# A change to a kernel

A Trainium2 kernel in raw Bass. Each change is traced through the code before it is run; then its result is given, and at the end why.

## The inputs

From the reference program:

~~~python
D_MODEL = 1024
BATCH = 1
SEQ = 256
DEPTH = 1
DEC_BATCH = 8
DEC_SEQ = 1
PAST_LEN = 1024
PAGE_SIZE = 128
POOL_WINDOWS = (2, 4, 8, 16)
N_POOL_GROUPS = len(POOL_WINDOWS)
POOL_GROUP_DIM = D_MODEL // 8
D_POOL = N_POOL_GROUPS * POOL_GROUP_DIM
POOL_STATE_LEN = max(POOL_WINDOWS) - 1
HEAD_DIM = 64
N_HEADS = D_MODEL // 128
D_ATT = N_HEADS * HEAD_DIM
Q_BLOCK = 128
FORGET_BIAS_INIT = 3.0
N_BRANCHES = 2
D_IN = D_POOL + 3 * D_ATT + N_HEADS + N_BRANCHES * D_MODEL
N_EXPERT_GROUPS = 4
EXPERTS_PER_GROUP = 8
N_EXPERTS = N_EXPERT_GROUPS * EXPERTS_PER_GROUP
TOP_K_IN_GROUP = 2
D_EXPERT = D_MODEL // 2
RMS_EPS = 1e-6
kernel_name = 'hybrid_pool_fox_hmoe_step'
~~~

The reference program's inputs, by name, type and shape:

~~~text
x_prompt: float32 [1, 256, 1024]
x_sample: float32 [8, 1, 1024]
cache_k: float32 [1, 80, 128, 8, 64]
cache_v: float32 [1, 80, 128, 8, 64]
cache_logf: float32 [1, 80, 128, 8]
state_pool: float32 [1, 8, 15, 512]
page_table: int32 [8, 8]
norm_mix: float32 [1, 1024]
w_in: float32 [1, 1024, 4104]
b_forget: float32 [1, 8]
w_pool: float32 [1, 4, 128, 128]
pool_scale: float32 [1, 512]
w_up_pool: float32 [1, 512, 1024]
w_up_att: float32 [1, 512, 1024]
w_out: float32 [1, 1024, 1024]
norm_ffn: float32 [1, 1024]
w_router_group: float32 [1, 1024, 4]
b_router_group: float32 [1, 4]
w_router_expert: float32 [1, 4, 1024, 8]
b_router_expert: float32 [1, 4, 8]
w_gate: float32 [1, 32, 1024, 512]
w_up: float32 [1, 32, 1024, 512]
w_down: float32 [1, 32, 512, 1024]
norm_final: float32 [1024]
~~~

## The kernel

This version passes the check below. Parts that the changes do not touch are left out, as marked.

~~~python
import numpy as np
import concourse.bass as bass
from concourse import mybir
from contextlib import ExitStack
F32 = mybir.dt.float32
I32 = mybir.dt.int32
ALU = mybir.AluOpType
ACT = mybir.ActivationFunctionType
AX = mybir.AxisListType
P = 128
D = 1024
DK = D // P
SEQ = 256
PB = SEQ // P
NS = 8
TOK = SEQ + NS
TPAD = SEQ + 32
HEADS, HD = 8, 64
DC = HEADS * HD
CC = DC // P
PAGES = 8
# ... lines 22 to 24 left out
WINDOWS = (2, 4, 8, 16)
PLEN = 15
PAD = 16
F2 = 64 + 8
GROUPS, PER_GROUP = 4, 8
EXPERTS = GROUPS * PER_GROUP
FE = 512
FC = FE // P
EPS = 1e-6
QSCALE = HD ** -0.5
BIG = 1e30
C_U, C_Q, C_K, C_V = 0, 1, 2, 3
# ... lines 37 to 40 left out
CAP = 32
RANKS = 288
MAXOVER = 2 * TOK // CAP
QUART = D // 4
SROW = SEQ + 4 * CAP
SLOT = 4096
RING = 9
# ... lines 48 to 52 left out
def constants():
# ... lines 54 to 57 left out
    sum8 = np.zeros((P, F2))
# ... lines 59 to 69 left out
    late = {
# ... lines 71 to 74 left out
        "block": np.tile(np.arange(1, 9) * float(CAP), (P, 1)),
# ... lines 76 to 95 left out
def columns(parts):
    at, out = 0, {}
# ... lines 98 to 101 left out
def build(nc, t):
    early, late, poolc, _ = constants()
    (ce, ne), (cl, nl), (cp, np_), (cm, nm) = columns(early), columns(late), columns(poolc), columns(moe_constants())
    ctx = ExitStack()
    with ctx:
        def sb(name, shape, dt=F32):
            return ctx.enter_context(nc.sbuf_tensor(name, shape, dt))
        def sem(name):
            return ctx.enter_context(nc.semaphore(name))
        ring = sb("ring", [P, RING * SLOT + P])
        x9 = sb("x9", [P, SLOT])
        slot = [ring[:, n * SLOT:(n + 1) * SLOT] for n in range(RING)] + [x9[:]]
# ... lines 114 to 125 left out
        cpa = end8[:, 1952 + 2 * DC:1952 + 2 * DC + np_]
        C = {n: cpa[:, a:b].rearrange("p (g n) -> p g n", g=CC) for n, (a, b) in cp.items()}
# ... lines 128 to 136 stand in the diff
        E = {n: cea[:, a:b] for n, (a, b) in ce.items()}
        L = {n: cla[:, a:b] for n, (a, b) in cl.items()}
        ident = E["ident"]
        nmix = sb("nmix", [P, DK])
        nffn = sb("nffn", [P, DK])
        ones = sb("ones", [P, P])[:]
        wf = sb("wf", [P, DK, 32])
        blocks = sb("blocks", [P, 256])
        wr = sb("wr", [P, DK, EXPERTS + GROUPS])
        br = blocks[:, 0:EXPERTS + GROUPS]
# ... lines 147 to 153 left out
        part = sb("part", [P, DC])
        rootB = part[:, 0:TOK]
        stat = sb("stat", [P, 32])
# ... lines 157 to 163 stand in the diff
        NFRONT = 7150
        front = sb("front", [P, NFRONT])
        at = [0]
# ... lines 167 to 197 left out
        f_ln = mk[0:F2, 0:TOK]
        sums = carve(NS * HEADS).rearrange("p (b n) -> p b n", b=NS)
        dens, pnew = m1, scs[:, :, PAGES]
# ... lines 201 to 212 stand in the diff
        hE = carve(P).rearrange("p (c g s) -> p c g s", c=2, g=2)
        hLast = xg[:, 0:P].rearrange("p (c g s) -> p c g s", c=2, g=2)
# ... lines 215 to 231 left out
        lg = temp(3 * 36).rearrange("p (b n) -> p b n", b=3)
# ... lines 233 to 243 left out
        psum = ctx.enter_context(nc.psum_tensor("bank", [P, 8 * 512], F32))
        bank = [psum[:, i * 512:(i + 1) * 512] for i in range(8)]
# ... lines 246 to 251 stand in the diff
        taken = [sem(f"bank{i}_taken") for i in range(8)]
# ... lines 253 to 282 left out
        last_step, where, before = [-1] * FRONT, {}, {}
# ... lines 284 to 303 left out
        turn, fills, big = {}, [0] * 8, [0]
        def assign(b, *label):
            if b is None:
                b = (BIG0, BIG1)[big[0] % 2]
# ... lines 308 to 314 stand in the diff
                assign({CC * C_Q + 2: SCORES, CC * C_Q + 3: TR}.get(a), "proj", a // CC, a % CC)
# ... lines 316 to 339 left out
            elif step in ("scores", "pT"):
                for f in range(2):
                    assign((PAIR if step == "scores" else PAIRT)[f], step, a, f)
# ... lines 343 to 357 stand in the diff
            sem(n) for n in ("x_sample_in", "x_prompt_in", "early_consts_in", "late_consts_in", "norm_mix_in", "forget_weights_in",
                             "page_index_in", "pool_weights_in", "router_in", "norm_final_in", "page_forgets_in"))
        out_tok, out_pool, out_y = sem("prompt_rows_written"), sem("outputs_written_by_pool"), sem("y_written")
# ... lines 361 to 369 stand in the diff
        s_xTs, in_bf = sem("x_sample_transposed"), sem("forget_bias_in")
        s_sqd, s_xT, s_rB, s_rootB, s_hT, s_diag, s_pif, s_pi, s_zero = (sem(n) for n in (
            "second_block_squared", "x_transposed", "roots_spread", "roots_spread_copied", "hT_ready", "roots_on_diagonal",
            "page_numbers_ready", "page_numbers_spread", "windows_padded"))
        s_prod2, s_pooled, s_spool, l_pool = (sem(n) for n in (
# ... lines 375 to 380 left out
        s_rmax, s_exp, s_probs, s_merge = sem("row_max_ready"), sem("prompt_exp_ready"), sem("probs_ready"), sem("branches_merged")
        s_gsh, s_gex, s_tsh, s_tex = (sem(n) for n in ("group_logits_shifted", "group_exp_ready", "top_logits_shifted", "top_exp_ready"))
        s_rr, s_slots, s_lst, s_blk, s_wr = (sem(n) for n in (
# ... lines 384 to 405 left out
        ident8 = ident[0:NS, 0:NS]
        BLOCKS = ((2, NS), (0, P), (1, P))
        BLOCKS_AT = 6
        def count_full(*label):
            b, n = turn[label]
            return filled[b], n + 1
        def count_taken(*label):
            b, n = turn[label]
            return taken[b], n + 1
# ... lines 415 to 421 stand in the diff
            if item[0] == "V" and item[1] % 4 != 3:
                return s_vused, 3 * (item[1] // 4) + item[1] % 4 + 1
            return count_full(*last_use[item])
        def wait_loaded(eng, *item):
            eng.wait_ge((s_pages if item[0] in "KV" else s_slot)[where[item]], loaded[item])
            return slot[where[item]]
# ... lines 428 to 440 left out
        block = ctx.enter_context(nc.Block())
        @block.sync
        def _(sp):
# ... lines 444 to 465 left out
            for n, q in enumerate(FREED):
                if q < FRONT:
                    sp.wait_ge(*count_used([i for i in STREAM if where[i] == q][-1]))
                elif q == 6:
                    sp.wait_ge(*count_full("pv", CC - 1))
                    sp.wait_ge(out_tok, 16 * 3)
                elif q == 7:
                    sp.wait_ge(*count_full("merge", DK - 1))
                elif q == 8:
# ... lines 475 to 481 stand in the diff
                sp.wait_ge(s_gu if m < 2 else s_dn, e + 1)
# ... lines 483 to 520 left out
        def _(pool):
            g = nc.gpsimd
            links = [0]
            def link(ins):
                links[0] += 1
                ins.then_inc(l_pool, 1)
                pool.wait_ge(l_pool, links[0])
            for tile in (uP, winA, winB):
                ins = g.memset(tile[:, :, 0:PAD], 0.0)
# ... lines 530 to 591 left out
        def _(act):
# ... lines 593 to 599 left out
            def full(*label):
                act.wait_ge(*count_full(*label))
                return bank[turn[label][0]]
            links = [0]
            def link(ins):
                links[0] += 1
                ins.then_inc(l_act, 1)
                act.wait_ge(l_act, links[0])
            squared = [0]
            def mean_square(b, n, out):
                if squared[0]:
# ... lines 611 to 625 stand in the diff
            act.wait_ge(s_pad, 2)
            s.activation(warm, eps, ACT.Sqrt)
            for b, n in ((0, P), (2, NS)):
                act.wait_ge(*((in_xs, 16) if b == 2 else (in_xp, 16)))
                mean_square(b, n, sqout)
            act.wait_ge(s_sqd, 1)
# ... lines 632 to 637 stand in the diff
                act.dma_start(state[0:NS * PLEN, :], t["state_pool"][0].rearrange("b j n -> (b j) n")).then_inc(in_pool, 16)
# ... lines 639 to 641 left out
            def router_loads():
                act.dma_start(nffn[:], t["norm_ffn"][0].rearrange("(p k) -> p k", p=P)).then_inc(in_route, 16)
                for g in range(GROUPS):
                    act.dma_start(wr[:, :, g * PER_GROUP:(g + 1) * PER_GROUP], t["w_router_expert"][0, g].rearrange("(k p) e -> p k e", p=P)).then_inc(in_route, 16)
                act.dma_start(wr[:, :, EXPERTS:], t["w_router_group"][0].rearrange("(k p) g -> p k g", p=P)).then_inc(in_route, 16)
# ... lines 647 to 652 stand in the diff
                    scale = QSCALE if a == C_Q else 1.0
                    src = full("proj", a, n)
# ... lines 655 to 659 left out
                elif step == "nat":
                    if a in (C_Q, C_V):
                        rows = slice(0, NS if a == C_Q else 4 * NS)
# ... lines 663 to 720 left out
                elif step == "pv":
                    s.copy(attT[:, a, 0:SEQ], full("pv", a)[:, 0:SEQ]).then_inc(taken[TR], 1)
                elif step == "out":
                    act.wait_ge(s_merge, DK)
                    act.wait_ge(out_pool, 16 * 6)
# ... lines 726 to 755 stand in the diff
                    s.activation(warm, eps, ACT.Exp)
# ... lines 757 to 778 left out
            act.wait_ge(s_pad, 8)
            act.wait_ge(s_smp, n_later + EXPERTS)
            s.activation(sqend[:, 0:QUART], bank[SACC][:, 0:QUART], ACT.Square, scale=D ** -0.5, accum_out=rowsq[:, 2]).then_inc(s_sq, 1)
            act.wait_ge(s_comb, n_later + EXPERTS)
            for half in range(2):
# ... lines 784 to 794 stand in the diff
            for q in range(2, 4):
                act.dma_start(y_s[q], yq[q * CAP:q * CAP + NS]).then_inc(out_ys, 16)
        @block.vector
        def _(dve):
            v = nc.vector
            links = [0]
            def link(ins):
                links[0] += 1
                ins.then_inc(l_dve, 1)
                dve.wait_ge(l_dve, links[0])
            def full(*label):
                dve.wait_ge(*count_full(*label))
                return bank[turn[label][0]]
            v.memset(eps, EPS).then_inc(s_pad, 1)
            v.memset(rowsq[:], 1.0).then_inc(s_pad, 1)
            v.memset(ones, 1.0).then_inc(s_pad, 1)
# ... lines 811 to 817 stand in the diff
                dve.wait_ge(s_rt, count)
                link(v.tensor_scalar(a, a, EPS, -0.5, ALU.add, ALU.mult))
                link(v.reciprocal(r, r))
# ... lines 821 to 829 stand in the diff
            dve.wait_ge(in_ce, 16)
            v.tensor_scalar(ridx[:], bank[SUM][:, 0:NS], float(RUNS), E["row"], ALU.mult, ALU.add).then_inc(s_ridx, 1)
            dve.wait_ge(in_xp, 16)
            dve.wait_ge(s_pad, 2)
            v.scalar_tensor_tensor(sqout2, x[:, 1], 1.0 / D, x[:, 1], ALU.mult, ALU.mult, accum_out=rowsq[:, 1]).then_inc(s_sqd, 1)
# ... lines 835 to 837 left out
            for b, n in BLOCKS:
                ins = v.tensor_scalar(diag[0:n, b, 0:n], ident[0:n, 0:n], root[0:n, b], None, ALU.mult)
# ... lines 840 to 844 left out
            dve.wait_ge(s_rootB, 1)
            v.tensor_tensor(hT[:, :, SEQ:TOK], hT[:, :, SEQ:TOK], rootB[:, SEQ:TOK].unsqueeze(1).to_broadcast([P, DK, NS]), ALU.mult).then_inc(s_hT, 1)
            for k in range(DK):
# ... lines 848 to 856 stand in the diff
                        dve.wait_ge(in_bf, 16 * 2)
                        v.tensor_scalar(f_z, full("fsum")[0:F2, 0:TOK], bf[:, 0:1], None, ALU.add).then_inc(s_fz, 1)
                        dve.wait_ge(s_fz, 1)
                        v.tensor_scalar(f_min, f_z, 0.0, None, ALU.min).then_inc(taken[CHAIN], 1)
# ... lines 861 to 896 left out
                    elif step == "sprod":
                        dve.wait_ge(*count_taken("proj", C_K, CC - 1))
                        link(v.memset(prod, 0.0))
                        for f in range(2):
                            r = slice(HD * f, HD * f + HD)
                            ins = v.tensor_tensor(prod[r, f], sT[r, C_Q], sT[r, C_K], ALU.mult)
# ... lines 903 to 906 left out
                    elif step == "pool":
                        src = full("pool")
                        for n in range(CC):
                            ins = v.scalar_tensor_tensor(pooledT[:, n, SEQ:TOK], sT[:, C_U, n], 1.0 / WINDOWS[n] - 1.0, src[:, n * NS:(n + 1) * NS], ALU.mult, ALU.add)
# ... lines 911 to 930 left out
                    elif step == "dsums":
                        dve.wait_ge(s_pex, 1)
                        v.tensor_reduce(sums, pvals.rearrange("p b j h -> p b h j"), AX.X, ALU.add).then_inc(s_psm, 1)
                        for f in range(2):
                            r = slice(HD * f, HD * f + HD)
                            ins = v.tensor_tensor(prod[r, 0], sT[r, C_V], pnew.rearrange("p b (c f) -> p f c b", f=2)[r, f], ALU.mult)
                        link(ins)
                        link(v.tensor_tensor(dens, full("den")[:, 0:NS * HEADS].rearrange("p (b n) -> p b n", b=NS), pnew, ALU.add))
                        for f in range(2):
                            r = slice(HD * f, HD * f + HD)
                            ins = v.reciprocal(prod[r, 1], dens.rearrange("p b (c f) -> p f c b", f=2)[r, f])
# ... lines 942 to 945 left out
                        link(v.tensor_tensor(prod[:, 0, :, four], full("datt", a)[:, 0:4 * CC].rearrange("p (c b) -> p c b", c=CC), prod[:, 0, :, four], ALU.add))
# ... lines 947 to 967 left out
                    elif step == "up":
                        dve.wait_ge(*count_taken("gate", a))
                        v.scalar_tensor_tensor(gates[:, a], gates[:, a], 1.0, full("up", a)[:, 0:TOK], ALU.add, ALU.mult).then_inc(taken[turn["up", a][0]], 1)
                    elif step == "merge":
                        dve.wait_ge(*count_taken("gate", DK + a))
                        dve.wait_ge(*count_taken("up", a))
                        v.scalar_tensor_tensor(gates[:, DK + a], gates[:, DK + a], 1.0, full("merge", a)[:, 0:TOK], ALU.add, ALU.mult).then_inc(taken[turn["merge", a][0]], 1)
# ... lines 975 to 1014 stand in the diff
                link(v.tensor_reduce(top, values, AX.X, ALU.max))
# ... lines 1016 to 1025 left out
            def turned(n, first=False):
                dve.wait_ge(s_xt, n + 1)
                for c in range(2):
                    ins = v.tensor_tensor(xgT[:, c], bank[GATHER][:, c * P:(c + 1) * P].rearrange("p (g s) -> p g s", g=4),
                                          nq[:, c].unsqueeze(2).to_broadcast([P, 4, CAP]), ALU.mult)
                    if first and c == 0:
                        ins.then_inc(s_xgE, 1)
# ... lines 1033 to 1039 stand in the diff
                by_group = r_oh.unsqueeze(3).to_broadcast([P, 3, GROUPS, PER_GROUP])
                link(v.tensor_tensor(ra.rearrange("p b (g e) -> p b g e", g=GROUPS), lg[:, :, 0:EXPERTS].rearrange("p b (g e) -> p b g e", g=GROUPS), by_group, ALU.mult))
# ... lines 1042 to 1055 left out
                v.scalar_tensor_tensor(rankp, full("ranks")[:, 0:96].rearrange("p (b n) -> p b n", b=3), 1.0, rr, ALU.add, ALU.mult).then_inc(taken[BIG0], 1)
# ... lines 1057 to 1085 left out
                link(v.tensor_scalar(over, cs, L["part"], None, ALU.is_le))
# ... lines 1087 to 1102 left out
            def rows(n, i, b=TDOWN):
# ... lines 1104 to 1131 left out
            def later_block(r):
# ... lines 1133 to 1143 left out
                turned(r + EXPERTS)
                gate_up(r + EXPERTS)
# ... lines 1146 to 1152 stand in the diff
            dve.wait_ge(s_comb, n_later + EXPERTS)
            ysq = yst.rearrange("p b (q n) -> p q b n", q=4)
# ... lines 1155 to 1169 stand in the diff
            v.scalar_tensor_tensor(yq, bank[SACC][:, 0:QUART], root[:, 2], normq, ALU.mult, ALU.mult).then_inc(s_fin, 1)
        @block.tensor
        def _(pe):
            m = nc.tensor
            def free(*label):
                b, n = turn[label]
# ... lines 1176 to 1202 stand in the diff
                    for g in range(4):
                        last = m.matmul(bank[GATHER][CAP * g:CAP * (g + 1), 0:QUART], sel[0:n, i, b], h2[0:n, b, g * QUART:(g + 1) * QUART],
# ... lines 1205 to 1230 left out
            def combine(n, i):
# ... lines 1232 to 1237 left out
                for b in range(PB):
                    for g in range(4):
                        rows = slice(CAP * g, CAP * (g + 1))
                        last = m.matmul(acc[:, g, b], back[rows, i, b * P:(b + 1) * P], ysb[rows, i], start=False, stop=False, skip_group_check=True)
                last.then_inc(s_comb, 1)
            def keep_warm(b, n):
                m.matmul(bank[b][:, 0:n * P], ident, ident.unsqueeze(1).to_broadcast([P, n, P]), start=True, stop=True, skip_group_check=True)
# ... lines 1245 to 1273 left out
            pe.wait_ge(s_pad, 3)
            pe.wait_ge(s_diag, 1)
# ... lines 1276 to 1283 stand in the diff
                    a, n = a // CC, a % CC
                    if a == C_Q:
                        if n == 0:
                            w = wait_loaded(pe, "w", 1).rearrange("p (k n) -> p k n", k=DK // 2)
                            for c in range(CC):
                                out = free("proj", C_Q, c)
                                if c > 1:
                                    pe.wait_ge(s_hT, 2 * c + 3)
                                for k in range(4):
# ... lines 1293 to 1298 stand in the diff
                        for k in range(4, DK):
                            last = m.matmul(out[:, 0:TOK], w[:, k - 4, n * P:(n + 1) * P], hT[:, k, 0:TOK], start=False, stop=k == DK - 1)
                        last.then_inc(filled[turn["proj", C_Q, n][0]], 1)
# ... lines 1302 to 1310 left out
                elif step == "nat":
                    pe.wait_ge(*count_taken("proj", a, CC - 1))
                    if a in (C_Q, C_V):
                        out = free("natS", a)
                        for n in range(CC):
                            rows, src = (NS, sT[:, C_Q, n]) if a == C_Q else (4 * NS, sT_all[:, n])
# ... lines 1317 to 1438 left out
                elif step in ("up", "merge"):
# ... lines 1440 to 1443 left out
                    if a == 0 and step == "merge":
                        pe.wait_ge(*count_taken("datt", 1))
                        pe.wait_ge(*count_taken("pv", CC - 1))
                    src = mixedT if step == "up" else attT
                    for k in range(CC):
                        last = m.matmul(out[:, 0:TOK], w[:, k, a * P:(a + 1) * P], src[:, k], start=k == 0, stop=k == CC - 1)
# ... lines 1450 to 1500 stand in the diff
                    out = free("ranks")
                    pe.wait_ge(s_rr, 1)
                    m.matmul(out[:, 0:3 * EXPERTS], L["earlier"], rr.rearrange("p b n -> p (b n)"), start=True, stop=False, skip_group_check=True)
                    m.matmul(out[:, EXPERTS:3 * EXPERTS], ones, rr[:, 0].unsqueeze(1).to_broadcast([P, 2, EXPERTS]), start=False, stop=False, skip_group_check=True)
# ... lines 1505 to 1511 stand in the diff
                    keep_warm(PART, 2)
# ... lines 1513 to 1579 left out
            def later_block(r):
# ... lines 1581 to 1593 left out
                pe.wait_ge(s_slot[later_home[2]], 16 * r + (later_base[2] + 16))
# ... lines 1595 to 1601 stand in the diff
        "w_pool", "pool_scale", "w_up_pool", "w_up_att", "w_out", "norm_ffn", "w_router_group", "b_router_group",
# ... lines 1603 to 1621 left out
~~~

## The check

Each version is built for the chip and then run in the instruction-level simulator with its race detector on. The run must end, and the outputs must be finite and agree with the reference within bounds. A version can fail by a data race, a semaphore race, a deadlock, NaN or inf, wrong values, a read of memory that it has not written, or a refusal by the build. The simulator fills memory that was never written with NaN and refuses most reads of bytes that still belong to an earlier tile. The race detector takes semaphore waits and drains, with what follows from them, as order. Queue order serves between TensorE's matmuls and transposes, except in the row-tile case below; on another engine it does not order a compute instruction's write after an earlier compute instruction's read, whatever the distance. It also counts as data races, when nothing orders them, two engines on one PSUM bank and 32-partition quadrant, reads included; two matmuls from different row tiles of one tiling mode into one bank and quadrant; and two Pool instructions in which different Q7 cores both read or both write the same 16 partitions, the cores being counted from each operand's start partition. A wait on an engine's compute instruction covers its earlier compute instructions. Most reads of SBUF or PSUM bytes last written under another tensor's name are refused, padding included.

## Change 1, to the kernel above

~~~diff
--- before.py
+++ after.py
@@ -128,9 +128,11 @@
         lfT = end8[:, 3 * D + 96:3 * D + 608].rearrange("p (b i h) -> p b i h", b=NS, i=RLEN)
         lfC = end8[:, 3 * D + 608:3 * D + 1120].rearrange("p (b i h) -> p b i h", b=NS, i=RLEN)
         gates = end8[:, 0:NT * TOK].rearrange("p (n t) -> p n t", n=NT)
-        x = x9[:, 0:3 * D].rearrange("p (b n) -> p b n", b=3)
+        x = slot[6][:, 0:3 * D].rearrange("p (b n) -> p b n", b=3)
+        xT = x9[:, 0:DK * TPAD].rearrange("p (k n) -> p k n", k=DK)
         samp, unew = x9[:, 3 * D:3 * D + DC], x9[:, 3 * D + DC:4 * D]
-        sqmoe = x9[:, 3 * D:4 * D]
+        sqsum = x9[:, 3 * D:3 * D + TPAD]
+        sqc = x9[:, 3 * D + TPAD:3 * D + 3 * TPAD].rearrange("p (i n) -> p i n", i=2)
         hT = sb("hT", [P, DK, TPAD])
         cea = sb("cea", [P, ne])
         cla = sb("cla", [P, nl])
@@ -157,7 +159,7 @@
         hmax, hsum, hinv = (stat[:, i:i + 4].rearrange("p (f b) -> p f b", f=2) for i in (0, 4, 8))
         nmax = stat[0:NS * HEADS, 12:13]
         rs4 = stat[:, 16:20].rearrange("p (b h) -> p b h", b=PB)
-        eps, warm, halfsq, halfroot = stat[:, 20:21], stat[:, 21:22], stat[:, 22:24], stat[:, 24:25]
+        eps, warm, halfroot = stat[:, 20:21], stat[:, 21:22], stat[:, 22:25].unsqueeze(2)
         rowsq = sb("rowsq", [P, 3, 1])
         root = sb("root", [P, 3, 1])
         rowt = sb("rowt", [P, 3, 1])
@@ -201,12 +203,11 @@
         spread_p = front[:, 0:NS * PAGES * 32 + 24]
         pvals = front[:, 0:NS * PAGES * 32].rearrange("p (b j w) -> p b j w", b=NS, j=PAGES)[:, :, :, 24:]
         sqout = mixedT.rearrange("p c n -> p (c n)")[:, 0:D]
-        sqout2 = slot[6][:, 0:D]
+        sqout2 = x9[:, 3 * D:4 * D]
         h2 = carve(3 * D, 0).rearrange("p (b n) -> p b n", b=3)
         xg = carve(QUART)
         xgT = carve(QUART).rearrange("p (c g s) -> p c g s", c=2, g=4)
         sel = carve(2 * 3 * CAP).rearrange("p (i b n) -> p i b n", i=2, b=3)
-        xT1 = front[:, at[0]:at[0] + D].rearrange("p (k t) -> p k t", k=DK)
         back = carve(2 * SROW).rearrange("p (i n) -> p i n", i=2)
         gu = carve(QUART)
         sg = carve(P).rearrange("p (c g s) -> p c g s", c=2, g=2)
@@ -246,6 +247,7 @@
         BIG0, BIG1, PART, SUM, QB, CHAIN, SCORES, TR = range(8)
         PAIR, PAIRT = (SCORES, QB), (TR, SUM)
         XBANK = (BIG0, BIG1, SCORES, TR)
+        RAWX = (PART, SUM, QB, CHAIN)
         GATHER, GATEUP, TDOWN, SACC, ACC = BIG0, PART, SUM, BIG1, QB
         acc = psum[:, ACC * 512:(ACC + 4) * 512].rearrange("p (q b n) -> p q b n", q=4, b=2)
         filled = [sem(f"bank{i}_filled") for i in range(8)]
@@ -308,7 +310,6 @@
                 big[0] += 1
             turn[label] = (b, fills[b])
             fills[b] += 1
-        TPOSE = [(CHAIN, 2, range(DK)), (BIG0, 0, range(4)), (QB, 0, range(4, 8)), (BIG1, 1, range(4)), (SCORES, 1, range(4, 6)), (BIG0, 1, range(6, 8))]
         rows_of = (P, P, NS)
         for step, a in PLAN:
             if step == "proj":
@@ -343,15 +344,11 @@
             elif step == "pv":
                 assign(TR, "pv", a)
             elif step == "out":
-                for half in range(2):
-                    assign((PART, QB)[half], "opart", half), assign(SUM, "osum", half)
-                for i in range(4):
-                    assign((BIG0, BIG1, SCORES, TR)[i], "out", i)
-            elif step == "norm":
-                for i, (b, _, _) in enumerate(TPOSE):
-                    assign(b, "hT", i)
+                for c in range(DK):
+                    assign((BIG0, BIG1)[c % 2], "out", c)
+                assign(PART, "logits"), assign(BIG0, "rows", 0), assign(SUM, "rows", 1)
             elif step == "route":
-                assign(PART, "logits"), assign(SUM, "logits0"), assign(BIG0, "ranks"), assign(PART, "tables")
+                assign(BIG0, "ranks"), assign(PART, "tables")
         s_slot = [sem(f"slot{i}_loaded") for i in range(NSLOT)]
         s_pages = [sem(f"slot{i}_pages_loaded") for i in range(FRONT)]
         in_xs, in_xp, in_ce, in_cl, in_nm, in_wf, in_pidx, in_pool, in_route, in_nf, in_lfp = (
@@ -361,9 +358,10 @@
         l_dve = sem("dve_link")
         s_rt, s_half, s_prod, s_smp = (sem(n) for n in ("square_roots_ready", "first_half_squared", "half_products_ready", "sample_rows_combined"))
         out_ys = sem("y_sample_written")
-        s_hsum, s_h2 = sem("half_squares_summed"), sem("second_rows_normalised")
+        s_h2, s_xsq, s_xsum, s_nat = (sem(n) for n in ("rows_normalised", "chunk_squared", "chunk_squares_added", "residual_rows_turned"))
+        s_x2, s_xraw, s_sums, s_roots = (sem(n) for n in ("raw_x_transposed", "raw_x_copied", "square_sums_copied", "roots_ready"))
         s_fin2, s_rsum = sem("second_block_ready"), sem("row_squares_summed")
-        s_sq, l_act, s_h, s_pad = sem("mean_squares_ready"), sem("act_link"), sem("rows_normalised"), sem("pads_set")
+        s_sq, l_act, s_pad = sem("mean_squares_ready"), sem("act_link"), sem("pads_set")
         s_fz, s_fexp, s_fw, s_fln, s_lf, s_lfd = (sem(n) for n in (
             "forget_logits_ready", "forget_exp", "forget_exp_plus_one", "forget_ln", "log_forget_ready", "page_forgets_summed"))
         s_ridx = sem("run_index_ready")
@@ -415,7 +413,7 @@
         last_use = {("w", i): ("proj", WHO[i][1], CC - 1) for i in range(4)}
         last_use.update({("g", n): ("gate", GPS * n + GPS - 1) for n in range(4)})
         last_use.update({("V", b): ("dpv", b // 4) for b in range(NS)})
-        last_use.update({("up", 0): ("up", DK - 1), ("up", 1): ("merge", DK - 1), ("out", 0): ("out", PB - 1), ("out", 1): ("out", 2 * PB - 1)})
+        last_use.update({("up", 0): ("up", DK - 1), ("up", 1): ("merge", DK - 1), ("out", 0): ("out", DK // 2 - 1), ("out", 1): ("out", DK - 1)})
         def count_used(item):
             if item[0] == "K":
                 return s_kused, 4 * item[1] + 4
@@ -475,7 +473,6 @@
                     sp.wait_ge(s_merge, DK)
                 else:
                     sp.wait_ge(s_inj, 1)
-                    sp.wait_ge(s_h2, 1)
                 load_matrix(sp, *ORDER[n], q)
             def slot_used(n):
                 e, m = ORDER[n - NSLOT]
@@ -611,15 +608,6 @@
                     act.wait_ge(s_sq, squared[0])
                 squared[0] += 1
                 s.activation(out[0:n, :], x[0:n, b, :], ACT.Square, scale=D ** -0.5, accum_out=rowsq[0:n, b]).then_inc(s_sq, 1)
-            def half_square(half):
-                act.wait_ge(*count_taken("out", PB * half + 1))
-                act.wait_ge(s_sq, squared[0])
-                squared[0] += 1
-                s.activation(sqmoe[:, 0:512], x[:, 1, half * 512:(half + 1) * 512], ACT.Square, scale=D ** -0.5, accum_out=halfsq[:, half:half + 1]).then_inc(s_sq, 1)
-            def turned_rows(i, n):
-                if i in (1, 2):
-                    act.wait_ge(*count_full("out", PB))
-                return full("hT", i)[:, 0:n * P].rearrange("p (k t) -> p k t", k=n)
             def square_root(blocks, count):
                 act.wait_ge(s_sq, count)
                 s.activation(root[:, blocks], rowsq[:, blocks], ACT.Sqrt, bias=eps).then_inc(s_rt, 1)
@@ -632,6 +620,9 @@
             square_root(slice(0, 3), 2)
             act.wait_ge(s_rB, 1)
             s.copy(rootB, bank[CHAIN][:, 0:TOK]).then_inc(s_rootB, 1)
+            for i in range(DK // 2):
+                act.wait_ge(s_x2, i + 1)
+                s.copy(xT[:, 2 * i:2 * i + 2, 0:SEQ], bank[RAWX[i]].rearrange("p (k n) -> p k n", k=2)).then_inc(s_xraw, 1)
             def late_loads():
                 act.dma_start(cla[:], t["c_late"]).then_inc(in_cl, 16)
                 act.dma_start(cpa[:], t["c_pool"]).then_inc(in_pool, 16)
@@ -647,6 +638,8 @@
                 act.dma_start(br[:, 0:EXPERTS], t["b_router_expert"][0].rearrange("g e -> (g e)").partition_broadcast(P)).then_inc(in_route, 16)
                 act.dma_start(br[:, EXPERTS:], t["b_router_group"].rearrange("o n -> (o n)").partition_broadcast(P)).then_inc(in_route, 16)
             late_loads()
+            act.wait_ge(s_x2, DK // 2 + 1)
+            s.copy(xT[:, :, SEQ:TOK], bank[SUM][:, 0:DK * NS].rearrange("p (k t) -> p k t", k=DK)).then_inc(s_xraw, 1)
             for step, a in PLAN:
                 if step == "proj":
                     a, n = a // CC, a % CC
@@ -726,30 +719,28 @@
                     act.dma_start(cma, t["c_pay"]).then_inc(in_moe, 16)
                     for g in range(4):
                         act.dma_start(normq[g * CAP:(g + 1) * CAP], t["norm_final"][g * QUART:(g + 1) * QUART].partition_broadcast(CAP)).then_inc(in_nq, 16)
-                    for half in range(2):
-                        src = full("opart", half)
-                        act.wait_ge(filled[SUM], turn["osum", half][1])
-                        s.copy(part[:], src[:]).then_inc(taken[turn["opart", half][0]], 1)
+                    act.wait_ge(out_tok, 16 * 3)
+                    for c in range(DK):
+                        act.wait_ge(*count_taken("out", c))
+                        if c > 2:
+                            act.wait_ge(s_xsum, c - 2)
+                        s.activation(sqc[:, c % 2, 0:TOK] if c else sqsum[:, 0:TOK], xT[:, c, 0:TOK], ACT.Square, scale=D ** -0.5).then_inc(s_xsq, 1)
                 elif step == "norm":
-                    act.wait_ge(out_tok, 16 * 3)
                     act.wait_ge(s_pad, 7)
                     s.activation(warm, eps, ACT.Sqrt)
-                    act.wait_ge(*count_taken("osum", 1))
-                    mean_square(2, NS, sqmoe)
-                    half_square(0)
-                    s.copy(hT[:, 0:4, 0:P], turned_rows(1, 4)).then_inc(taken[TPOSE[1][0]], 1)
-                    s.copy(xT1[:, 0:4], turned_rows(3, 4)).then_inc(taken[TPOSE[3][0]], 1)
-                    act.wait_ge(*count_taken("out", PB))
-                    mean_square(0, P, sqmoe)
-                    square_root(slice(0, 3, 2), 5)
-                    s.copy(hT[:, 4:8, 0:P], turned_rows(2, 4)).then_inc(taken[TPOSE[2][0]], 1)
-                    s.copy(hT[:, :, SEQ:TOK], full("hT", 0)[:, 0:DK * NS].rearrange("p (k t) -> p k t", k=DK)).then_inc(taken[TPOSE[0][0]], 1)
-                    half_square(1)
-                    s.copy(xT1[:, 6:8], turned_rows(5, 2)).then_inc(taken[TPOSE[5][0]], 1)
-                    act.wait_ge(s_hsum, 1)
-                    s.activation(root[:, 1], rowsq[:, 1], ACT.Sqrt, bias=eps).then_inc(s_rt, 1)
-                    act.wait_ge(s_hsum, 2)
-                    s.activation(h2[:, 1].rearrange("t (k p) -> t p k", k=DK), x[:, 1].rearrange("t (p k) -> t p k", k=DK), ACT.Copy, scale=root[:, 1]).then_inc(s_h2, 1)
+                    act.wait_ge(s_sums, 1)
+                    s.activation(root[:], rowsq[:], ACT.Sqrt, bias=eps).then_inc(s_rt, 1)
+                    act.wait_ge(s_roots, 1)
+                    for i in range(2):
+                        src = full("rows", i)
+                        s.activation(h2[0:NS, 2].rearrange("t (k p) -> t p k", k=DK)[:, 64 * i:64 * i + 64], src[0:NS].rearrange("t (p k) -> t p k", k=DK),
+                                     ACT.Copy, scale=root[0:NS, 2]).then_inc(taken[(BIG0, SUM)[i]], 1)
+                    for q in range(4):
+                        act.wait_ge(s_nat, q + 1)
+                        for b in range(PB):
+                            ins = s.activation(h2[:, b].rearrange("t (k p) -> t p k", k=DK)[:, 32 * q:32 * q + 32], acc[:, q, b].rearrange("t (p k) -> t p k", k=DK),
+                                               ACT.Copy, scale=root[:, b])
+                    ins.then_inc(s_h2, 1)
                 elif step == "route":
                     act.wait_ge(s_inj, 1)
                     act.dma_start(normf, t["norm_final"].partition_broadcast(P)).then_inc(in_nf, 16)
@@ -784,11 +775,11 @@
                 if half:
                     act.wait_ge(s_prod, 1)
                 for b in range(PB):
-                    act.wait_ge(s_sq, 7 + 2 * half + b)
+                    act.wait_ge(s_sq, 3 + 2 * half + b)
                     s.activation(sqend[:, 0:512].rearrange("p (q n) -> p q n", q=2), acc[:, 2 * half:2 * half + 2, b], ACT.Square, scale=D ** -0.5,
                                  accum_out=rs4[:, b, half:half + 1]).then_inc(s_sq, 1)
             act.wait_ge(s_rsum, 2)
-            square_root(slice(0, 3), 11)
+            square_root(slice(0, 3), 7)
             act.wait_ge(s_rsum, 3)
             s.activation(yst[:, 1], yst[:, 1], ACT.Copy, scale=root[:, 1]).then_inc(s_fin2, 1)
             act.wait_ge(s_fin, 2)
@@ -811,7 +802,7 @@
             v.memset(bf[:], 0.0)
             v.memset(wf[:], 0.0).then_inc(s_pad, 1)
             v.memset(nmax, 0.0).then_inc(s_pad, 1)
-            v.memset(hT[:, :, TOK:TPAD], 0.0).then_inc(s_pad, 1)
+            v.memset(xT[:, :, TOK:TPAD], 0.0).then_inc(s_pad, 1)
             def roots(blocks, squares, count):
                 a, r, t2 = rowsq[:, blocks], root[:, blocks], rowt[:, blocks]
                 dve.wait_ge(s_sq, squares)
@@ -821,9 +812,6 @@
                 link(v.tensor_tensor(t2, r, r, ALU.mult))
                 link(v.tensor_tensor(t2, t2, a, ALU.mult))
                 return v.scalar_tensor_tensor(r, t2, 1.5, r, ALU.add, ALU.mult)
-            def normalise(b, n):
-                v.tensor_scalar(h2[0:n, b].rearrange("t (k p) -> t p k", k=DK), x[0:n, b].rearrange("t (p k) -> t p k", k=DK), root[0:n, b], None,
-                                ALU.mult).then_inc(s_h, 1)
             dve.wait_ge(in_pidx, 16)
             v.tensor_copy(pidf[:], pidx[:]).then_inc(s_pif, 1)
             dve.wait_ge(s_pi, 1)
@@ -848,9 +836,11 @@
                 dve.wait_ge(s_xT, 1 + k // 2)
                 src = bank[XBANK[k // 2]][:, (k % 2) * SEQ:(k % 2 + 1) * SEQ]
                 v.scalar_tensor_tensor(hT[:, k, 0:SEQ], src, nmix[:, k:k + 1], rootB[:, 0:SEQ], ALU.mult, ALU.mult).then_inc(s_hT, 1)
-            def add_out(i):
-                xs = x[:, i % PB, i // PB * 512:(i // PB + 1) * 512]
-                v.scalar_tensor_tensor(xs, full("out", i)[:], 0.5, xs, ALU.mult, ALU.add).then_inc(taken[turn["out", i][0]], 1)
+            def add_squares(c):
+                dve.wait_ge(s_xsq, c + 1)
+                if c > 1:
+                    dve.wait_ge(s_xsum, c - 1)
+                v.tensor_tensor(sqsum[:, 0:TOK], sqsum[:, 0:TOK], sqc[:, c % 2, 0:TOK], ALU.add).then_inc(s_xsum, 1)
             def run_plan():
                 for step, a in PLAN:
                     if step == "fsum":
@@ -975,40 +965,29 @@
                         dve.wait_ge(*count_taken("merge", a))
                         v.tensor_tensor(hT[:, a, 0:TOK], gates[:, a], gates[:, DK + a], ALU.add).then_inc(s_merge, 1)
                     elif step == "out":
-                        for half in range(2):
-                            xs = x[0:NS, 2, half * 512:(half + 1) * 512]
-                            v.scalar_tensor_tensor(xs, full("osum", half)[0:NS], 0.5, xs, ALU.mult, ALU.add).then_inc(taken[SUM], 1)
-                            add_out(half)
+                        dve.wait_ge(s_xraw, DK // 2 + 1)
+                        for c in range(DK):
+                            v.scalar_tensor_tensor(xT[:, c, 0:TOK], full("out", c)[:, 0:TOK], 0.5, xT[:, c, 0:TOK], ALU.mult, ALU.add).then_inc(taken[turn["out", c][0]], 1)
+                            if c > 1:
+                                add_squares(c - 1)
                     elif step == "norm":
-                        dve.wait_ge(s_merge, DK)
+                        dve.wait_ge(in_route, 16 * (GROUPS + 4))
                         dve.wait_ge(out_pool, 16 * 6)
                         dve.wait_ge(out_tok, 16 * 3)
-                        add_out(2)
-                        link(roots(slice(0, 3, 2), 5, 2))
-                        normalise(2, NS)
-                        normalise(0, P)
-                        dve.wait_ge(in_route, 16 * (GROUPS + 4))
-                        add_out(3)
-                        dve.wait_ge(s_sq, 6)
-                        v.tensor_tensor(rowsq[:, 1], halfsq[:, 0:1], halfsq[:, 1:2], ALU.add).then_inc(s_hsum, 1)
-                        src = full("hT", 4)
-                        v.tensor_copy(xT1[:, 4:6], src[:, 0:256].rearrange("p (k t) -> p k t", k=2)).then_inc(taken[TPOSE[4][0]], 1)
-                        dve.wait_ge(s_hsum, 1)
-                        link(v.tensor_scalar(halfroot, rowsq[:, 1], EPS, -0.5, ALU.add, ALU.mult))
-                        src = full("logits0")
                         v.memset(wE, 0.0)
                         link(v.memset(lg[:, 2], 0.0))
-                        for b, at in ((0, 0), (2, 36)):
-                            n = rows_of[b]
-                            ins = v.scalar_tensor_tensor(lg[0:n, b], src[0:n, at:at + 36], root[0:n, b], br[0:n], ALU.mult, ALU.add)
-                        ins.then_inc(taken[SUM], 1)
-                        a, r, t2 = halfroot, root[:, 1], rowt[:, 1]
-                        dve.wait_ge(s_rt, 3)
+                        src = full("logits")
+                        v.tensor_copy(rowsq[:, 0:2, 0], src[:, 108:110])
+                        v.tensor_copy(rowsq[0:NS, 2], src[0:NS, 110:111]).then_inc(s_sums, 1)
+                        dve.wait_ge(s_sums, 1)
+                        link(v.tensor_scalar(halfroot, rowsq[:], EPS, -0.5, ALU.add, ALU.mult))
+                        r, t2 = root[:], rowt[:]
+                        dve.wait_ge(s_rt, 2)
                         link(v.reciprocal(r, r))
                         link(v.tensor_tensor(t2, r, r, ALU.mult))
-                        link(v.tensor_tensor(t2, t2, a, ALU.mult))
-                        v.scalar_tensor_tensor(r, t2, 1.5, r, ALU.add, ALU.mult).then_inc(s_hsum, 1)
-                        dve.wait_ge(s_hsum, 2)
+                        link(v.tensor_tensor(t2, t2, halfroot, ALU.mult))
+                        v.scalar_tensor_tensor(r, t2, 1.5, r, ALU.add, ALU.mult).then_inc(s_roots, 1)
+                        dve.wait_ge(s_roots, 1)
                     elif step == "route":
                         route()
             def first_of_equals(out, values, top, n, scratch):
@@ -1033,7 +1012,10 @@
                 ins.then_inc(s_xgT, 1)
             def route():
                 src = full("logits")
-                v.scalar_tensor_tensor(lg[:, 1], src[:, 0:36], root[:, 1], br[:], ALU.mult, ALU.add).then_inc(taken[PART], 1)
+                for b in (2, 0, 1):
+                    n = rows_of[b]
+                    ins = v.scalar_tensor_tensor(lg[0:n, b], src[0:n, 36 * b:36 * b + 36], root[0:n, b], br[0:n], ALU.mult, ALU.add)
+                ins.then_inc(taken[PART], 1)
                 dve.wait_ge(*count_taken("logits"))
                 grp = lg[:, :, EXPERTS:]
                 first_of_equals(r_oh, grp, r_gm, GROUPS, r_t4)
@@ -1146,7 +1128,7 @@
                 hidden(r + EXPERTS)
                 rows(r + EXPERTS, 0)
             n_later = later_blocks(dve, later_block)
-            dve.wait_ge(s_sq, 6)
+            dve.wait_ge(l_dve, links[0])
             v.memset(rowsq[:], 1.0).then_inc(s_pad, 1)
             dve.wait_ge(in_nf, 16)
             dve.wait_ge(in_nq, 16 * 4)
@@ -1155,15 +1137,15 @@
             nfq = normf.rearrange("p (q n) -> p q n", q=4)
             for half in (1, 0):
                 if half == 0:
-                    dve.wait_ge(s_sq, 9)
+                    dve.wait_ge(s_sq, 5)
                 qs = slice(2 * half, 2 * half + 2)
                 v.tensor_tensor(ysq[:, qs], acc[:, qs], nfq[:, qs].unsqueeze(2).to_broadcast([P, 2, PB, QUART]), ALU.mult).then_inc(s_prod, 1)
             dve.wait_ge(s_ssum, 1)
             v.tensor_copy(rowsq[:, 2], bank[GATEUP][:, 0:1]).then_inc(s_rsum, 1)
-            dve.wait_ge(s_sq, 11)
+            dve.wait_ge(s_sq, 7)
             v.tensor_tensor(rowsq[:, 0:2], rs4[:, :, 0:1], rs4[:, :, 1:2], ALU.add).then_inc(s_rsum, 1)
             dve.wait_ge(s_rsum, 2)
-            roots(slice(0, 3), 11, 4).then_inc(s_rsum, 1)
+            roots(slice(0, 3), 7, 3).then_inc(s_rsum, 1)
             dve.wait_ge(s_rsum, 3)
             dve.wait_ge(s_prod, 2)
             v.tensor_scalar(yst[:, 0], yst[:, 0], root[:, 0], None, ALU.mult).then_inc(s_fin, 1)
@@ -1176,27 +1158,25 @@
                 if n:
                     pe.wait_ge(taken[b], n)
                 return bank[b]
-            def transposes(i):
-                k, b, chunks = TPOSE[i]
-                out = free("hT", i)
-                pe.wait_ge(*(count_taken("osum", 1) if b == 2 else count_taken("out", b + chunks[0] // 4 * PB)))
-                n = rows_of[b]
-                for c in chunks:
-                    at = c - chunks[0]
-                    last = m.transpose(out[:, at * n:(at + 1) * n], x[0:n, b, c * P:(c + 1) * P], ident[0:n, 0:n])
-                last.then_inc(filled[k], 1)
+            def turned_logits(out, c):
+                pe.wait_ge(*count_taken("out", c))
+                for b, n in enumerate(rows_of):
+                    m.matmul(out[0:n, 36 * b:36 * b + 36], xT[:, c, b * P:b * P + n], wr[:, c], start=(b, c) == (0, 0), stop=False, skip_group_check=True)
+            def square_sums(out, src, last):
+                for b, n in enumerate(rows_of):
+                    ins = m.matmul(out[0:n, 108 + b:109 + b], src[:, b * P:b * P + n], ones[:, 0:1], start=False, stop=last, skip_group_check=True)
+                return ins
             def inject():
-                for i in range(2 * PB):
-                    pe.wait_ge(*count_taken("out", i))
-                pe.wait_ge(*count_taken("osum", 1))
                 pe.wait_ge(*count_taken("datt", 1))
-                for i in range(len(TPOSE)):
-                    pe.wait_ge(*count_taken("hT", i))
                 for q in range(4):
-                    m.matmul(bank[ACC + q], ident, x[:, 0:PB, q * QUART:(q + 1) * QUART], start=True, stop=False, skip_group_check=True)
-                for g in range(4):
-                    last = m.matmul(bank[SACC][CAP * g:CAP * (g + 1), 0:QUART], ident[0:NS, 0:CAP], x[0:NS, 2, g * QUART:(g + 1) * QUART],
-                                    start=True, stop=False, skip_group_check=True)
+                    for c, b in ((2 * q, 0), (2 * q, 1), (2 * q + 1, 0), (2 * q + 1, 1)):
+                        last = m.matmul(acc[:, c // 2, b, c % 2 * P:(c % 2 + 1) * P], xT[:, c, b * P:(b + 1) * P], ident,
+                                        start=b == 0 and c % 2 == 0, stop=False, skip_group_check=True)
+                    last.then_inc(s_nat, 1)
+                for c in range(DK):
+                    g = c // 2
+                    last = m.matmul(bank[SACC][CAP * g:CAP * (g + 1), c % 2 * P:(c % 2 + 1) * P], xT[:, c, SEQ:TPAD], ident,
+                                    start=c % 2 == 0, stop=False, skip_group_check=True)
                 last.then_inc(s_inj, 1)
             def gather(i):
                 for b, n in BLOCKS:
@@ -1276,8 +1256,17 @@
             for b, n in BLOCKS:
                 last = m.matmul(bank[CHAIN][:, b * P:b * P + n], ones[0:n], diag[0:n, b, 0:n], start=True, stop=True)
             last.then_inc(s_rB, 1)
-            for _ in range(6):
-                m.matmul(bank[SUM][:, 0:P], ident, ident, start=True, stop=True)
+            for i in range(DK // 2):
+                if i == 1:
+                    pe.wait_ge(s_ridx, 1)
+                elif i == 2:
+                    pe.wait_ge(s_hT, 1)
+                elif i == 3:
+                    pe.wait_ge(s_rootB, 1)
+                for c in (2 * i, 2 * i + 1):
+                    for b in range(PB):
+                        last = m.transpose(bank[RAWX[i]][:, (c % 2) * SEQ + b * P:(c % 2) * SEQ + (b + 1) * P], x[:, b, c * P:(c + 1) * P], ident)
+                last.then_inc(s_x2, 1)
             pe.wait_ge(s_pad, 6)
             for step, a in PLAN:
                 if step == "proj":
@@ -1293,6 +1282,10 @@
                                     if not c:
                                         pe.wait_ge(s_hT, max(k, 1) + 2)
                                     m.matmul(out[:, 0:TOK], w[:, k, c * P:(c + 1) * P], hT[:, k, 0:TOK], start=k == 0, stop=False)
+                            pe.wait_ge(s_xraw, DK // 2)
+                            for c in range(DK):
+                                last = m.transpose(bank[SUM][:, c * NS:(c + 1) * NS], x[0:NS, 2, c * P:(c + 1) * P], ident8)
+                            last.then_inc(s_x2, 1)
                             pe.wait_ge(s_hT, DK + 1)
                         w = wait_loaded(pe, "w", 2).rearrange("p (k n) -> p k n", k=DK // 2)
                         out = bank[turn["proj", C_Q, n][0]]
@@ -1450,51 +1443,31 @@
                     last.then_inc(filled[turn[step, a][0]], 1)
                 elif step == "out":
                     w = [slot[where["out", i]].rearrange("p (k n) -> p k n", k=DK) for i in range(2)]
-                    for half in range(2):
-                        wait_loaded(pe, "out", half)
-                        out = free("opart", half)
+                    logits = free("logits")
+                    pe.wait_ge(s_wr, 1)
+                    for c in range(DK):
+                        half, at = c // (DK // 2), c % (DK // 2)
+                        if at == 0:
+                            wait_loaded(pe, "out", half)
+                        out = free("out", c)
                         for k in range(DK):
-                            pe.wait_ge(s_merge, k + 1)
-                            g = 32 * (k % 4)
-                            last = m.matmul(out[g:g + 32, :], hT[:, k, SEQ:TPAD], w[half][:, k], start=k < 4, stop=k >= 4)
-                        last.then_inc(filled[turn["opart", half][0]], 1)
-                    for i in range(2 * PB):
-                        out = free("out", i)
-                        half, b = i // PB, i % PB
-                        for k in range(DK):
-                            if k == 4 and i >= PB:
-                                for block in ((1, 3), (2, 0))[i - PB]:
-                                    transposes(block)
-                            last = m.matmul(out[:], hT[:, k, b * P:(b + 1) * P], w[half][:, k], start=k == 0, stop=k == DK - 1)
-                        last.then_inc(filled[turn["out", i][0]], 1)
-                        if i < 2:
-                            out = free("osum", i)
-                            pe.wait_ge(*count_taken("opart", i))
-                            m.matmul(out[0:NS, :], E["sum8"][:, 0:NS], part[:], start=True, stop=True).then_inc(filled[SUM], 1)
-                elif step == "norm":
-                    out, out0 = free("logits"), free("logits0")
-                    pe.wait_ge(s_wr, 1)
-                    for i in range(1, 3):
-                        pe.wait_ge(*count_taken("hT", i))
-                    for k in range(DK):
-                        m.matmul(out0[:, 0:36], hT[:, k, 0:P], wr[:, k], start=k == 0, stop=k == DK - 1)
-                    transposes(4)
-                    transposes(5)
-                    pe.wait_ge(*count_taken("hT", 0))
-                    for k in range(DK):
-                        last = m.matmul(out0[0:NS, 36:72], hT[:, k, SEQ:TOK], wr[:, k], start=k == 0, stop=k == DK - 1)
-                    last.then_inc(filled[SUM], 1)
-                    pe.wait_ge(*count_taken("hT", 3))
-                    for k in range(4):
-                        m.matmul(out[:, 0:36], xT1[:, k], wr[:, k], start=k == 0, stop=False)
-                    for i in range(4, 6):
-                        pe.wait_ge(*count_taken("hT", i))
-                    for k in range(4, DK):
-                        last = m.matmul(out[:, 0:36], xT1[:, k], wr[:, k], start=False, stop=k == DK - 1)
-                    last.then_inc(filled[PART], 1)
+                            if not c:
+                                pe.wait_ge(s_merge, k + 1)
+                            last = m.matmul(out[:, 0:TOK], w[half][:, k, at * P:(at + 1) * P], hT[:, k, 0:TOK], start=k == 0, stop=k == DK - 1)
+                        last.then_inc(filled[turn["out", c][0]], 1)
+                        if c:
+                            turned_logits(logits, c - 1)
+                    pe.wait_ge(s_xsum, DK - 2)
+                    square_sums(logits, sqsum, False)
+                    turned_logits(logits, DK - 1)
+                    pe.wait_ge(s_xsq, DK)
+                    square_sums(logits, sqc[:, (DK - 1) % 2], True).then_inc(filled[PART], 1)
+                    for i in range(2):
+                        out = free("rows", i)
+                        for c in range(4 * i, 4 * i + 4):
+                            last = m.transpose(out[0:NS, c % 4 * P:(c % 4 + 1) * P], xT[:, c, SEQ:TOK], ident)
+                        last.then_inc(filled[(BIG0, SUM)[i]], 1)
                 elif step == "route":
-                    pe.wait_ge(*count_taken("datt", 1))
-                    keep_warm(CHAIN, 4)
                     inject()
                     pe.wait_ge(*count_taken("logits"))
                     keep_warm(PART, 1)
@@ -1505,7 +1478,6 @@
                     m.matmul(out[:, 2 * EXPERTS:3 * EXPERTS], ones, rr[:, 1], start=False, stop=True, skip_group_check=True).then_inc(filled[BIG0], 1)
                     keep_warm(PART, 2)
                     pe.wait_ge(*count_taken("ranks"))
-                    pe.wait_ge(s_h, 2)
                     pe.wait_ge(s_h2, 1)
                     pe.wait_ge(s_sel, 1)
                     gather(0)
@@ -1595,7 +1567,7 @@
                 down(later_home[2], range(FC)).then_inc(s_dn, 1)
                 combine(r + EXPERTS, 0)
             n_later = later_blocks(pe, later_block)
-            pe.wait_ge(s_sq, 7)
+            pe.wait_ge(s_sq, 3)
             pe.wait_ge(s_gusb, n_later + EXPERTS)
             m.matmul(bank[GATEUP][:, 0:1], M["same"], rowsq[:, 2], start=True, stop=True).then_inc(s_ssum, 1)
 _INS = ["x_prompt", "x_sample", "cache_k", "cache_v", "cache_logf", "state_pool", "page_table", "norm_mix", "w_in", "b_forget",
~~~

### Trace

1. Hunks in order.
- `x` moves to `slot[6]`; `xT` = x9[0:2304], `sqsum` = x9[3072:3360], `sqc` = x9[3360:3936].
- `halfroot` = stat[22:25]; `sqout2` = x9[3072:4096]; `xT1` removed.
- `RAWX` = PART, SUM, QB, CHAIN; `TPOSE` removed.
- Turns: out c on BIG0/BIG1, logits PART, rows BIG0/SUM.
- Seven semaphores added, `s_hsum` and `s_h` removed.
- `last_use` becomes ("out",3), ("out",7); the x9 reload waits only `s_inj`.
- ACT: `xT` copies, chunk squares, one Sqrt, `h2` from PSUM; `s_sq` counts drop by 4.
- DVE: pad memset moves to `xT`; adds into `xT`, `add_squares`, new roots, three logit blocks; tail counts.
- PE: raw transposes, transposed out-projection, `turned_logits`, `square_sums`, new `inject`.

2. Early transposes. Does a RAWX bank still have a reader? SUM waits `s_ridx` 1, QB `s_hT` 1, CHAIN `s_rootB` 1. PART has only the earlier `s_diag` wait; its earlier use is in left-out lines. ACT copy i waits `s_x2` i+1 and reads a bank PE has left. The sample transposes into SUM follow `pe.wait_ge(s_xraw, 4)`, and all later PE work queues behind them.

3. Can `act.wait_ge(s_x2, 5)` before the plan block PE? The fifth increment comes in Q, n=0. The waits `s_hT` ≥ 3 (c=0), 7 (c=2), 9 (c=3) match XBANK being vacated, which marks Q as the first projection, so no `taken` from ACT is needed yet. `s_xraw` 4 needs `s_x2` 4, which needs `s_rootB`, given by ACT before its copy loop. No cycle forms. The first later writer of SUM is not printed.

4. `x` in slot 6. The last read is the sample transpose (`s_x2` 5), which ACT waits for, and which every later `filled` covers. DVE's read is covered by `act.wait_ge(s_sqd, 1)`. What else lives in slot 6 is in left-out lines. The printed readers of `hT` use 0:TOK, so dropping its pad memset exposes no printed read. `xT[:, c, SEQ:TPAD]` is read in `inject`; the memset is the sixth `s_pad` increment, and PE has `wait_ge(s_pad, 6)`.

5. Out-projection. `w[half][:, k, at*P:(at+1)*P]` gives features half·512 + at·128 = c·128, matching chunk c of `xT`; output [128, 264] fits a bank. c=0 waits `s_merge` 1..8. `free("out", c)` waits for the take of c−2. DVE waits `s_xraw` 5 before updating `xT` in place. Half 0 is last used at c=3, half 1 at c=7, as `last_use` says.

6. Squares. ACT c=0 writes `sqsum`; c=1 writes sqc[1], c=2 sqc[0]. c=3 rewrites sqc[1] after `s_xsum` 1 (add of chunk 1). c=7 waits 5, the add that read sqc[1]. `add_squares(1)` waits `s_xsq` 2, covering `sqsum`; `add_squares(6)` waits `s_xsq` 7 and `s_xsum` 5. Six adds give `s_xsum` 6 = DK−2, PE's wait. Chunk 7 enters through sqc[1] after `s_xsq` 8, so all eight chunks are counted once. The overlap with `samp`/`unew` is closed by `out_pool` 96 and `out_tok` 48 on ACT. Each wait points to a lower chunk.

7. PART accumulation. The Trainium skill, "PSUM — Partial Sum Buffer", says a first matmul clears the written bits of the whole bank on the quadrants it writes, and a later one overwrites where the bit is clear. Only (b,c) = (0,0) starts, on 128 partitions. Columns 36:72, 72:108 and 108:111 are therefore overwritten at first touch, then added to; the groups use disjoint columns. `s_wr` is now awaited one step earlier; its producer is left out. DVE alone reads PART, and `keep_warm(PART, 1)` follows `count_taken("logits")`.

8. Roots. DVE writes rowsq[:,0:2] and rowsq[0:8,2], then `s_sums`; ACT's Sqrt and DVE's `halfroot` only read `rowsq`. ACT's write of `root` follows `s_sums`, which covers DVE's `diag` reads. DVE waits `s_rt` 2, now the second Sqrt. Could rowsq[8:,2] be negative? `roots` rewrites `a` in place, and whether it ran on block 2 earlier is left out. Of block 2 of `root`, `lg[0:n, b]` and `h2[0:NS, 2]` take rows 0:8.

9. `inject`. Bank ACC+q: the first matmul starts, the other three overwrite columns 256:384, 128:256, 384:512 and set their bits, so `combine` adds. SACC is BIG1, last read at out 7; `turned_logits(logits, 7)` waited for that take. Quadrant g starts at c=2g and overwrites 128:256 at c=2g+1. Earlier readers of banks 4..7 are covered by `s_xsq` 8 (ACT) and the out takes (DVE). Contraction is 128 rows throughout, so no row tiles arise.

10. `h2`. The rows copies map [8,64,8] to [8,64,8]; the acc copies map [128,32,8], feature 256q + 8p + k landing at p+32q, k. ACT reads bank ACC+q after `s_nat` q+1 while PE fills another bank. `free("ranks")` waits for ACT's take of rows 0 on BIG0. `pe.wait_ge(s_h2, 1)` covers all ACT copies before `gather`, later SUM use and `combine`. The removed `s_merge` wait on DVE is implied by `full("out", 0)`.

11. x9 reload after `s_inj` only. `inject` holds the last `xT` read; the Trainium skill, "TensorE: Matmul & The Clock Gate", says matmuls end in program order. PE waited `s_xsq` 8, `s_xsum` 6 and take 7 beforehand, so ACT and DVE have finished with x9.

12. Tail. `s_sq` is 2 after the start, 3 after the SACC square; the loop waits 3,4,5,6 and ends at 7. DVE's 5 and 7, PE's 3 and `s_rt` 3 agree. Is the `rowsq` memset safe without `s_sq` 6? ACT's read was covered by `s_rt` 2, DVE's by its link. Is `l_dve` ≥ `links[0]` reachable? Every `link` waits for that value itself, and the following `roots` needs `links[0]`+1, so the count stands there already.

13. Weighing. No printed line gives a race, a cycle or a wrong index. Open points lie in left-out lines: slot 6 tenants, early PART use, the producer of `s_wr`. The riskiest new access is ACT reading `acc` while PE is still injecting, closed by `act.wait_ge(s_nat, q + 1)` and `pe.wait_ge(s_h2, 1)`. The version should pass.

Verdict before the run: it passes the check (chance of passing: 73 in 100).

### Result

The version passed the check. It also gave the right result on a Trainium2 chip.

## Why change 1 passed

A near version failed with a data race:

~~~text
PsumBankConflict: PSUM bank conflict (core 0): Activation READ(bank) and the earlier DVE READ(bank) both use PSUM bank 2, partitions 0-31, and nothing orders them: the earlier instruction is DVE instruction #240 and engine Activation is only synchronized with DVE instructions through #236.
Prior Instruction I-1559 : DVE TensorScalarPtr out=[dt.float32@rowsq_set+2:[[3, 8], [1, 1]]] in=[dt.float32@bank_set+1134:[[4096, 8], [1, 1]], 0.000001, -0.5] op0=AluOpType.add reverse0=False op1=AluOpType.mult reverse1=False apply_transpose=False is_tensor_scalar_addr=False is_scalar_tensor_tensor=False is_tensor_tensor_scan=False negate_second_output=False  update:S[dve_link]++1
[cut]
~~~

From that version to this one (the hunks that bear on the fault; 4 others are left out):

~~~diff
--- before.py
+++ after.py
@@ -729,7 +729,6 @@
                     act.wait_ge(s_pad, 7)
                     s.activation(warm, eps, ACT.Sqrt)
-                    src = full("logits")
-                    s.activation(root[:, 0:2, 0], src[:, 108:110], ACT.Sqrt, bias=eps)
-                    s.activation(root[0:NS, 2], src[0:NS, 110:111], ACT.Sqrt, bias=eps[0:NS]).then_inc(s_rt, 1)
+                    act.wait_ge(s_sums, 1)
+                    s.activation(root[:], rowsq[:], ACT.Sqrt, bias=eps).then_inc(s_rt, 1)
                     act.wait_ge(s_roots, 1)
                     for i in range(2):
@@ -979,11 +978,13 @@
                         link(v.memset(lg[:, 2], 0.0))
                         src = full("logits")
-                        v.tensor_scalar(rowsq[:, 0:2, 0], src[:, 108:110], EPS, -0.5, ALU.add, ALU.mult)
-                        link(v.tensor_scalar(rowsq[0:NS, 2], src[0:NS, 110:111], EPS, -0.5, ALU.add, ALU.mult))
+                        v.tensor_copy(rowsq[:, 0:2, 0], src[:, 108:110])
+                        v.tensor_copy(rowsq[0:NS, 2], src[0:NS, 110:111]).then_inc(s_sums, 1)
+                        dve.wait_ge(s_sums, 1)
+                        link(v.tensor_scalar(halfroot, rowsq[:], EPS, -0.5, ALU.add, ALU.mult))
                         r, t2 = root[:], rowt[:]
                         dve.wait_ge(s_rt, 2)
                         link(v.reciprocal(r, r))
                         link(v.tensor_tensor(t2, r, r, ALU.mult))
-                        link(v.tensor_tensor(t2, t2, rowsq[:], ALU.mult))
+                        link(v.tensor_tensor(t2, t2, halfroot, ALU.mult))
                         v.scalar_tensor_tensor(r, t2, 1.5, r, ALU.add, ALU.mult).then_inc(s_roots, 1)
                         dve.wait_ge(s_roots, 1)
~~~

The easiest place to break was the "logits" turn of PART (bank 2). Two engines need its square sums in columns 108:111: ScalarE for the Sqrt and VectorE for the refinement term. The rule is stated in the check and in the Trainium skill, "PSUM — Partial Sum Buffer": two engines on one bank and quadrant collide, even when both only read. The message agrees with it.

In the near version each engine waited only on `full("logits")`, which orders it after TensorE but not after the other engine. The message's DVE operand `bank_set+1134` is 2·512+110 on 8 partitions, which is `src[0:NS, 110:111]` written into `rowsq[0:NS, 2]`. The Activation read is cut from the message. It is likely one of the two Sqrt instructions on `src[:, 108:110]` or `src[0:NS, 110:111]`.

The passing version removes ScalarE from the bank for that turn. VectorE copies the sums out with `v.tensor_copy(rowsq[0:NS, 2], src[0:NS, 110:111]).then_inc(s_sums, 1)`, and that increment also covers the copy before it. ScalarE does `act.wait_ge(s_sums, 1)` and takes the Sqrt of `rowsq` in SBUF. The scaled term goes to `halfroot`, so `rowsq` is not rewritten while ScalarE reads it. The near version on a chip: not run.

The trace in hindsight. The forecast was right. Steps 7 and 8 decided it: one reader of PART in the logits turn, with the Sqrt behind `s_sums`. Step 13 ranked `acc` as riskiest, but the near run failed on PART.

Step 7's "DVE alone reads PART" holds for that turn, not for the whole kernel. ScalarE earlier copies `bank[RAWX[0]]`, which is PART, and `s_xraw` orders that copy. Step 2's "only the earlier `s_diag` wait" omits `pe.wait_ge(s_pad, 3)`. Step 6's "Each wait points to a lower chunk" is too strong: ScalarE's square of chunk c waits for `count_taken("out", c)`, the same chunk. No cycle follows, since VectorE gives that take before it waits for the square of chunk c.

Steps 2, 4, 7 and 8 rested on left-out lines, and step 3 guessed that Q is the first projection. The pass settles these for the runs made: slot 6 tenants, early PART use, `s_wr` and `rowsq[8:,2]` caused no failure.

To carry over. When a change moves a statistic into a PSUM bank that ScalarE and VectorE both consume, list every reader of that bank in that turn. A shared wait on the matmul's semaphore does not order the two readers; either one engine copies the values to SBUF and signals the other, or a semaphore stands between the reads.
